# A change to a kernel

A Trainium2 kernel in raw Bass. Each change is traced through the code before it is run; then its result is given, and at the end why.

## The inputs

From the reference program:

~~~python
D_MODEL = 1024
BATCH = 1
SEQ = 256
DEPTH = 1
N_FOX_HEADS = 8
FOX_HEAD_DIM = 64
FOX_WIDTH = N_FOX_HEADS * FOX_HEAD_DIM
N_DIFF_HEADS = 4
DIFF_QK_DIM = 64
DIFF_V_DIM = 2 * DIFF_QK_DIM
DIFF_QK_WIDTH = N_DIFF_HEADS * 2 * DIFF_QK_DIM
DIFF_WIDTH = N_DIFF_HEADS * DIFF_V_DIM
MIX_WIDTH = FOX_WIDTH + DIFF_WIDTH
IN_SIZES = (FOX_WIDTH, FOX_WIDTH, FOX_WIDTH, N_FOX_HEADS,
            DIFF_QK_WIDTH, DIFF_QK_WIDTH, DIFF_WIDTH)
IN_WIDTH = sum(IN_SIZES)
IN_SPLITS = tuple(int(v) for v in np.cumsum(IN_SIZES)[:-1])
ROPE_THETA = 500000.0
ROPE_DIM = DIFF_QK_DIM // 4
D_FF = 2816
FFN_RESIDUAL_WEIGHT = 0.5
Q_BLOCK = 128
RMS_EPS = 1e-6
HG_HEADS = 8
HG_DK = 128
HG_DV = 128
HG_WIDTH = HG_HEADS * HG_DK
HG_CHUNK = 64
AT_HEADS = 8
AT_DH = 128
AT_WIDTH = AT_HEADS * AT_DH
MOBA_BLOCK = 256
MOBA_TOPK = 3
Q_CHUNK = 16
REL_BUCKETS = 32
REL_MAX_DIST = 128
D_FF_2 = -(-8 * D_MODEL // (3 * 256)) * 256
N_BRANCH = 2
NORM_EPS = 1e-6
IN_COLS = sum(IN_SIZES_2)
def setup_inputs(seed=0):
    out = dict(first_inputs(seed))
    for name, value in second_inputs(seed + 1).items():
        if name != "x":
            out[name + "_2"] = value
    return out
def setup_inputs(seed=0):
    import zlib
    import numpy as np
    out = dict(_drawn_inputs(seed))
    spreads = {}
    factors = {'ffn1_post_g': 3.858,
     'mix_post_g': 3.547,
     'fox_forget_b': 8.0,
     'diff_lambda_q1': 8.0,
     'diff_subln_g': 4.626,
     'ffn2_pre_g': 5.476,
     'ffn2_post_g': 7.928,
     'attn_norm_g_2': 5.625,
     'hg_out_norm_g_2': 8.0,
     'q_norm_g_2': 8.0,
     'k_norm_g_2': 8.0,
     'rel_bias_table_2': 5.003,
     'ffn_norm_g_2': 5.363}
    for name, (base, spread) in spreads.items():
        noise = np.random.default_rng([zlib.crc32(name.encode()), seed]).standard_normal(out[name].shape)
        drawn = base * np.exp(spread * noise) if base else spread * noise
        out[name] = __import__('jax').numpy.asarray(drawn.astype(out[name].dtype))
    for name, factor in factors.items():
        out[name] = (out[name] * factor).astype(out[name].dtype)
    return out
~~~

## The kernel

This version passes the check below. Parts that the changes do not touch are left out, as marked.

~~~python
from contextlib import ExitStack
import numpy as np
import concourse.bass as bass
from concourse import mybir
F32 = mybir.dt.float32
F32R = mybir.dt.float32r
BF16 = mybir.dt.bfloat16
U8 = mybir.dt.uint8
ALU = mybir.AluOpType
ACT = mybir.ActivationFunctionType
AX = mybir.AxisListType.X
P = 128
S = 256
TT = S // P
D = 1024
KT = D // P
# ... lines 17 to 19 left out
BLK = 512
RING = 3
PIECE = 2048
# ... lines 23 to 33 left out
FQ, FK, FV, DQ, DK, DV, MIX = (512 * n for n in range(7))
# ... lines 35 to 39 left out
N_WIN = N_FFN1 + FFN_PIECES
N_WOUT = N_WIN + 12
N_FFN2 = N_WOUT + 4
N_WIN2 = N_FFN2 + FFN_PIECES
# ... lines 44 to 49 left out
TURN_AFTER = {T_WOUT: N_WOUT, T_WOUT2: N_WAT}
# ... lines 51 to 53 left out
C_ID, C_TRI, C_ONES, C_MASK, C_COS, C_SIN, C_SAME = 0, 128, 256, 384, 512, 528, 544
C_END = 608
HG_FIRST, HG_LEAD, MOBA_FIRST = 24, 3, 56
HG_STEPS = (8, 6, 6)
HG_PIECES = 8
MOBA_Q_SQUARES = [44, 48]
WIN_GROUPS = [1, 0]
# ... lines 61 to 67 stand in the diff
HALF = 64
QX, QY, QZ, QN = 0, 48, 80, 96
HG_BANK_USES = TT * (1 + N_RADIX)
R_LAM, R_FB, R_END = 0, 256, 264
G_TURN, G_QG, G_KG, G_GAM, G_END = 0, 72, 73, 74, 90
def constants():
    c = np.zeros((P, C_END), np.float32)
# ... lines 75 to 97 left out
def per(ap, m):
    n = ap.shape[1]
    return ap.rearrange("p (k o) -> p k o", o=1).to_broadcast([ap.shape[0], n, m])
def build(nc, x_d, wg_d, wu_d, wd_d, win_d, wout_d, win2_d, whg_d, wat_d, wout2_d,
          fixed_d, rows_d, post_d, bias_parts_d, level_d, out_d, row_d, skew_d):
    with ExitStack() as ctx:
# ... lines 104 to 112 left out
        raw = sb("raw", [P, RING, PIECE])
        whi = sb("whi", [P, RING, PIECE], F32R)
        wlo = sb("wlo", [P, RING, PIECE], F32R)
# ... lines 116 to 123 left out
        proj = sb("proj", [P, TT, PROJ])
# ... lines 125 to 153 left out
        den = sb("den", [P, 4])
        rden = sb("rden", [P, 12])
# ... lines 156 to 173 left out
        def heads(ap, n):
            return ap.rearrange("p (h n) -> p h n", h=n)
# ... lines 176 to 180 left out
        raw_in = [sem(f"raw_in{s}") for s in range(RING)]
        hi_ready, lo_ready, piece_used = sem("hi_ready"), sem("lo_ready"), sem("piece_used")
# ... lines 183 to 206 left out
        rden_ready, ratio_ready, mixed = sem("rden_ready"), sem("ratio_ready"), sem("mixed")
# ... lines 208 to 210 left out
        pT_full, pT_a, pT_d, pv_done, o_out = sem("pT_full"), sem("pT_a"), sem("pT_d"), sem("pv_done"), sem("o_out")
# ... lines 212 to 221 left out
        for f in (N_FFN1, N_FFN2, N_FFN3):
            EXTRA[f + FFN_PIECES - 1] = 0
        for n in (N_WIN, N_FFN2, N_WIN2, N_FFN3):
            EXTRA[n], EXTRA[n + 1] = 1, 2
        extra_hi = [proj_rounded[:, 0, TOEP:TOEP + PIECE], proj_rounded[:, 0, 4096:4096 + PIECE],
                    proj_rounded[:, 1, 4096:4096 + PIECE]]
        extra_lo = [proj_rounded[:, 1, TOEP:TOEP + PIECE], proj_rounded[:, 0, 4096 + PIECE:4096 + 2 * PIECE],
                    proj_rounded[:, 1, 4096 + PIECE:4096 + 2 * PIECE]]
        def split_weights(k):
# ... lines 231 to 236 stand in the diff
                former -= RING
            return former
        block = ctx.enter_context(nc.Block())
        def landed(k, r):
            return 32 * (k // RING + (1 if k % RING == 2 else 0)) + 32 * r
        turned = acc[:, 1, :, :]
        def pair(p):
# ... lines 244 to 253 left out
            return score_banks(p)[:, h, S:S + P] if p < 8 else early(p)[:, h * P:(h + 1) * P]
        def late_both(p):
            return score_banks(p)[:, :, 0:S] if p < 8 else heads(late(p), 2)
        def early_both(p):
            return score_banks(p)[:, :, S:S + P] if p < 8 else heads(early(p), 2)
        def o_place(p, h, t):
            return gu[:, 1 - t, 0:P]
        def fox_place(p):
# ... lines 262 to 268 stand in the diff
            return (acc[:, 0, :, :], tp)[b]
        def total(m, t, b):
            return wout_banks(b)[:, t, :] if m == 1 else acc[:, t, b, :]
        def laid(p, h0):
            q = 4 * h0 + 4 + sum(MOBA_BEHIND) * (p % 4)
            out = []
            for n in MOBA_BEHIND if p % 4 < 3 else MOBA_LAST:
# ... lines 276 to 288 left out
        def win_place(b, t):
            if b < 3:
                return proj[:, t, DQ + b * BLK:DQ + (b + 1) * BLK]
# ... lines 292 to 294 left out
        fox_q, fox_k = (heads(proj[:, t, FOX_TURNED:FOX_TURNED + 4 * S], 4) for t in range(TT))
# ... lines 296 to 298 left out
        decay_parts = heads(decay_words.bitcast(BF16), 3)
        aug_words = [heads(proj[:, t, FOX_AUG:FOX_AUG + 4 * P], 4) for t in range(TT)]
        aug_q, aug_k = (heads(proj[:, t, FOX_AUG:FOX_AUG + 4 * P].bitcast(BF16), 4) for t in range(TT))
# ... lines 302 to 317 left out
        def turned_place(u, t, h):
            if u in (T_WHG, T_WOUT2):
                return [heads(proj_rounded[:, t, col + h * BLK:col + (h + 1) * BLK], 4) for col in (HF, HG)]
# ... lines 321 to 337 left out
        for name in ("pre0", "post0", "pre1", "diff", "post1", "pre2", "post2", "pre3", "moba_q", "moba_k", "hg",
# ... lines 339 to 341 left out
            elif name in ("moba_q", "moba_k"):
# ... lines 343 to 359 left out
        ACC_AFTER = [N_WIN, N_FFN2, N_WIN2, N_FFN3, N_END]
# ... lines 361 to 379 left out
            return attnT[:, 1, 4 * t:4 * t + 4, :].rearrange("p h n -> p (h n)")
        def product_n(r, t):
            return TT * (r + 1) + t + 1
        def decayed(t):
            return proj[:, t, AV:AV + D]
        def in_blocks(ap, m):
            return ap.rearrange("p (h b n) -> p h b n", h=16, n=4 * m)
# ... lines 387 to 398 stand in the diff
            def gate_or_up(w, k, r, c):
                dst = raw[:, k % RING, :].rearrange("p (k n) -> p k n", k=KT)
                load(k, r, [(dst[:, 4 * a:4 * a + 4, :],
                             w.rearrange("(k p) n -> p k n", p=P)[:, 4 * a:4 * a + 4, bass.ds(c * FC, FC)])
                            for a in range(2)])
            def down(f, k, r, c):
                dst = raw[:, k % RING, :].rearrange("p (k n) -> p k n", k=2)
                load(k, r, [(dst[:, w, :], wd_d[f][bass.ds(c * FC + w * P, P), :]) for w in range(2)])
            def x_part(t, h):
                sp.dma_start(x[:, t, h * BLK:(h + 1) * BLK], x_d[t * P:(t + 1) * P, h * BLK:(h + 1) * BLK])\
                  .then_inc(x_in[2 * t + h], 16)
            def half_piece(j, a):
                dst = raw[:, j, :].rearrange("p (k n) -> p k n", k=4)
                for w, m in enumerate((wg_d[0], wu_d[0])):
                    sp.dma_start(dst[:, 2 * a:2 * a + 2, w * FC:(w + 1) * FC],
# ... lines 414 to 424 left out
            def ffn(f, n0):
# ... lines 426 to 431 left out
                if f == 0:
                    sp.dma_start(fixed[:, G_END + P:], fixed_d[:, G_END + P:]).then_inc(fixed_in, 16)
                gate_or_up(wu_d[f], n0 + 3, 0, 1)
                down(f, n0 + 4, 0, 0)
                with sp.Fori(2, NC - 1) as c:
# ... lines 437 to 444 left out
            def wide(w, k, r, col, j):
                dst = raw[:, k % RING, :].rearrange("p (k n) -> p k n", k=4)
                src = w.rearrange("(k p) n -> p k n", p=P)
                load(k, r, [(dst[:, 2 * a:2 * a + 2, :], src[:, 4 * j + 2 * a:4 * j + 2 * a + 2, bass.ds(col, BLK)])
# ... lines 449 to 456 left out
            def post_gain(m):
                if m:
                    sp.wait_ge(x_half, 2 * TT * m)
                else:
                    sp.wait_ge(dve_setup, 1)
                sp.dma_start(post[:, :], post_d[m:m + 1, :].to_broadcast([P, D])).then_inc(post_in, 16)
# ... lines 463 to 469 left out
            two_blocks(wout_d, N_WOUT, [(0, 1), (1, 1), (0, 0), (1, 0)])
            ffn(1, N_FFN2)
# ... lines 472 to 477 left out
            with sp.Fori(2, 6) as i:
# ... lines 479 to 483 left out
            for t in range(TT):
                for b in range(2):
                    for c in range(2 if t and b else 1):
                        sp.wait_ge(x_half, bank_n(4, t, b) + c)
                        at = slice(b * BLK + c * S, b * BLK + (c + 1) * S) if t and b else slice(b * BLK, (b + 1) * BLK)
                        sp.dma_start(out_d[t * P:(t + 1) * P, at], x[:, t, at]).then_inc(out_in, 16)
            sp.wait_ge(out_in, 16 * (2 * TT + 1))
        @block.tensor
        def _(pe):
            def three(out, hi, lo, w_hi, w_lo, start, stop, after_first=None):
                pe.matmul(out, hi, w_hi, start=start, stop=False)
                if after_first is not None:
                    after_first()
                pe.matmul(out, hi, w_lo, start=False, stop=False)
                return pe.matmul(out, lo, w_hi, start=False, stop=stop)
            def half(k, r, banks, j, t, u=None, tiles=range(4), first_j=0, after_first=None):
                if t == 0 and tiles[0] == 0:
                    pe.wait_ge(lo_ready, k + 1 + 3 * r)
                w_hi, w_lo = (w.rearrange("p (k n) -> p k n", k=4) for w in split_weights(k))
                for a in tiles:
                    hi, lo = stationary(u, t, j, a)
                    mm = three(banks[:, t, :], hi, lo,
                               w_hi[:, a, :], w_lo[:, a, :], start=j == first_j and a == 0, stop=j != first_j and a == 3,
# ... lines 507 to 527 left out
            def turn_by_rows(banks, a, src):
                for n in range(2):
                    at = slice(64 * n, 64 * n + 64)
# ... lines 531 to 553 left out
            def first_block():
# ... lines 555 to 568 left out
                def product(j, t, a, rests=None):
                    w_hi, w_lo = (w.rearrange("p (k n) -> p k n", k=4)[:, a, :] for w in split_weights(j))
                    hi, lo = (place[:, a, :] for place in turned_place(u, t, j))
                    pe.matmul(gu[:, t, :], hi, w_hi, start=j == 0 and a == 0, stop=False)
                    pe.matmul(gu[:, t, :], lo, w_hi, start=False, stop=False)
                    if rests is not None:
                        pe.wait_ge(*rests)
                    return pe.matmul(gu[:, t, :], hi, w_lo, start=False, stop=j == 1 and a == 3)
# ... lines 577 to 597 left out
                pe.wait_ge(hi_ready, 1)
                product(0, 0, 3, rests=(lo_ready, 1))
# ... lines 600 to 607 left out
                pe.wait_ge(hi_ready, 2)
                product(1, 0, 2, rests=(lo_ready, 2))
# ... lines 610 to 634 left out
            def ffn(f, n0, u_next):
# ... lines 636 to 652 left out
                def features(k, r, banks):
                    pe.wait_ge(lo_ready if k != n0 + 2 else hi_ready, k + 1 + 3 * r)
                    w_hi, w_lo = (w.rearrange("p (k n) -> p k n", k=KT) for w in split_weights(k))
# ... lines 656 to 659 left out
                    if k == n0 + 2:
                        pe.wait_ge(lo_ready, k + 1)
# ... lines 662 to 666 left out
                def down(k, r, hT, first, t, ends=False):
                    if t == 0:
                        pe.wait_ge(lo_ready, k + 1 + 3 * r)
                    w_hi, w_lo = (w.rearrange("p (k n) -> p k n", k=2) for w in split_weights(k))
# ... lines 671 to 677 left out
                def last_down(k, t):
                    if t == 0:
                        pe.wait_ge(lo_ready, k + 1)
                    w_hi, w_lo = (w.rearrange("p (k n) -> p k n", k=2) for w in split_weights(k))
# ... lines 682 to 783 left out
            def turn_weights(p):
# ... lines 785 to 791 left out
                if pair(p)[0] == 0:
# ... lines 793 to 797 left out
                    pe.wait_ge(rden_ready, p + 1)
# ... lines 799 to 810 left out
            def values(p):
# ... lines 812 to 814 left out
                if kind == 0:
# ... lines 816 to 827 left out
                    mm.then_inc(pv_done, 1)
# ... lines 829 to 841 left out
                mm.then_inc(pv_done, 1)
# ... lines 843 to 845 left out
            def diff_and_fox():
# ... lines 847 to 881 left out
                for p in range(4, 8):
# ... lines 883 to 896 left out
                    products(FOX_BEHIND[p][1])
# ... lines 898 to 908 left out
            def two_heads(n):
# ... lines 910 to 913 left out
                elif n == 7:
                    pe.wait_ge(rstd_row, 3)
                elif n:
                    pe.wait_ge(head_sum, 2 * n - 4)
                pe.wait_ge(lo_ready, k + 1)
                w_hi, w_lo = (w.rearrange("p (k n) -> p k n", k=KT) for w in split_weights(k))
                for a in range(2):
                    for i in range(KT):
                        both = act_in[:, i, :, :].rearrange("p a n -> p (a n)")
                        pe.matmul(banks[:, a, :], w_hi[:, i, a * P:(a + 1) * P], both, start=i == 0, stop=False)
                for a in range(2):
                    for i in range(KT):
                        mm = pe.matmul(banks[:, a, 0:S], w_lo[:, i, a * P:(a + 1) * P], act_in[:, i, 0, :],
                                       start=False, stop=i == KT - 1)
                    mm.then_inc(piece_used if a else head_full, 1)
            def hg_diagonal(t):
# ... lines 930 to 933 left out
                for h in range(8):
                    for a in range(2):
                        at = slice(a * HALF, (a + 1) * HALF)
# ... lines 937 to 939 left out
            def hg_four(r, t):
# ... lines 941 to 943 left out
                for h in range(8):
                    for a in range(2):
                        at = slice(a * HALF, (a + 1) * HALF)
# ... lines 947 to 1018 left out
            half(N_WOUT + 1, 0, wout_banks(1), 1, 0, tiles=[2, 3], first_j=1)
            half(N_WOUT + 1, 0, wout_banks(1), 1, 1, first_j=1)
            pe.wait_ge(fox_lo_ready, 3)
            half(N_WOUT + 2, 0, wout_banks(0), 0, 0, tiles=[0, 1, 2], first_j=1)
            pe.wait_ge(fox_lo_ready, 4)
            half(N_WOUT + 2, 0, wout_banks(0), 0, 0, tiles=[3], first_j=1).then_inc(acc_bank, 1)
            half(N_WOUT + 3, 0, wout_banks(1), 0, 0, first_j=1).then_inc(acc_bank, 1)
            half(N_WOUT + 2, 0, wout_banks(0), 0, 1, first_j=1)
            half(N_WOUT + 3, 0, wout_banks(1), 0, 1, tiles=[0], first_j=1)
            turn_x_half(T_FFN2, 0)
            half(N_WOUT + 3, 0, wout_banks(1), 0, 1, tiles=[1], first_j=1)
            turn_x_half(T_FFN2, 1)
            half(N_WOUT + 3, 0, wout_banks(1), 0, 1, tiles=[2, 3], first_j=1)
            start_block(T_FFN2, N_FFN2, gu)
            ffn(1, N_FFN2, T_WIN2)
# ... lines 1034 to 1109 left out
            start_block(T_FFN3, N_FFN3, gu)
            ffn(2, N_FFN3, None)
        @block.scalar
        def _(act):
            def hi(k, r=0):
                act.wait_ge(raw_in[k % RING], landed(k, r))
                if isinstance(r, int) and k >= RING and k not in EXTRA:
# ... lines 1117 to 1123 stand in the diff
                for i in which:
                    f = turn_n(u) + i
                    act.wait_ge(turn_scaled, scaled_n(f))
                    act.activation(turned_place(u, *FILLS[u][i])[0], heads(tmp[:, f % 2, :], 4), ACT.Copy)\
                       .then_inc(act_hi_ready, 1)
            def x_sums(m, t):
                if m:
# ... lines 1131 to 1143 left out
            def norms_between(m, u, n1):
# ... lines 1145 to 1147 left out
                if u in (T_WIN, T_WIN2):
                    hi(n1 + 2)
# ... lines 1150 to 1155 left out
                if u in (T_FFN2, T_FFN3):
                    hi(n1 + 2)
# ... lines 1158 to 1162 left out
            def ffn(f, n0, n1):
# ... lines 1164 to 1176 left out
                def hidden(c, a):
                    act.wait_ge(h_ready, h0 + 2 * c + 1 + a)
                    act.activation(hT_hi[:, a, :], hid[:, a, :], ACT.Copy).then_inc(hT_hi_ready, 1)
# ... lines 1180 to 1190 left out
                act.activation(row, turned_rstd, ACT.Copy).then_inc(rstd_row, 1)
                act.wait_ge(hT_full, 3 * f + 1)
                act.activation(hT_hi[:, :, :], turned_hid, ACT.Copy).then_inc(hT_hi_ready, 1)
# ... lines 1194 to 1212 left out
                if n1 is not None:
                    hi(n1)
                edge_silu(last - 2, NC - 1, 1)
                for t in range(TT):
                    if t and n1 is not None:
                        hi(n1 + 1)
                    act.wait_ge(hT_full, 3 * f + 2 + t)
                    act.activation(last_hT(act_hi, t), heads(gu[:, t, 0:S], 2), ACT.Copy).then_inc(hT_hi_ready, 1)
            def evac(g, used, dst):
                act.wait_ge(piece_used, used)
                src = block_banks(g)[:, 0, :]
                act.activation(dst, heads(src, 8) if len(dst.shape) == 3 else src, ACT.Copy, scale=rstd[:, 0:1])\
# ... lines 1225 to 1230 left out
            def next_hi(n0, g0, h):
                if h % 2:
                    hi(n0 + h // 2 + RING)
            def after(n0, g0, h):
                block_out(n0, g0, h)
                next_hi(n0, g0, h)
            def q_out(p):
                kind, i = pair(p)
                act.wait_ge(qkT_full, p + 1)
                if kind == 1:
                    act.activation(q_sb[:, 0, :], turned[:, 0, 0:S], ACT.Copy, scale=FOX_SCALE).then_inc(qT_ready, 1)
                elif kind == 0:
                    act.activation(fox_q[:, i, :], turned[:, 0, 0:S], ACT.Copy, scale=FOX_SCALE).then_inc(qT_ready, 1)
                else:
                    act.activation(q_sb[:, :, :], heads(turned[:, 0, :], 2), ACT.Copy,
                                   scale=cols[:, G_QG:G_QG + 1]).then_inc(qT_ready, 1)
            def exps(p):
                act.wait_ge(nmax_ready, p + 1)
                if p:
                    act.wait_ge(pT_full, p)
                    act.wait_ge(rden_ready, p)
                src = logits(p)
                if pair(p)[0]:
                    n = 4 * (p % 2)
                    for r, part in enumerate((late_half, early_half)):
                        cols = slice(S, 3 * P) if r else slice(0, S)
                        for h in range(2):
                            at = 2 * r + h
                            ins = act.activation(e_sb[:, h, cols], part(p, h) if p < 8 else src[:, h, cols], ACT.Exp,
                                                 bias=nmx[:, n + at:n + at + 1], accum_out=den[:, at:at + 1])
# ... lines 1261 to 1263 left out
                for h in range(2):
                    act.activation(e_sb[:, h, 0:S], late_half(p, h), ACT.Exp, bias=nmx[:, n + h:n + h + 1],
                                   accum_out=den[:, h:h + 1])
                    last = act.activation(e_sb[:, h, S:3 * P], early_half(p, h), ACT.Exp,
                                          bias=nmx[:, n + 2 + h:n + 3 + h], accum_out=den[:, 2 + h:3 + h])
                last.then_inc(exp_done, 1)
            def fox_hi(p):
                act.wait_ge(o_out, p + 1)
                act.activation(heads(act_hi[:, p - 4, :], 2), fox_scaled(p), ACT.Copy).then_inc(fox_hi_ready, 1)
            def weights_out(p):
                act.wait_ge(pT_full, p + 1)
                if p:
                    act.wait_ge(pv_done, p)
                n = (4 * P, S, 3 * P)[pair(p)[0]]
                to = pT_sb if pair(p)[0] else fox_pT
                act.activation(to[:, 0, 0:n], turned[:, 0, 0:n], ACT.Copy).then_inc(pT_a, 1)
            def diff_and_fox():
                def first_out(p):
                    n = 6 * (p % 2)
                    act.wait_ge(pv_done, p + 1)
                    act.wait_ge(rden_ready, p + 1)
                    act.activation(proj[:, 0, MIX + BLK + p * P:MIX + BLK + (p + 1) * P], o_place(p, 0, 0), ACT.Copy,
                                   scale=rden[:, n + 2:n + 3]).then_inc(o_first, 1)
                def squares(i):
                    act.wait_ge(o_out, i + 1)
                    act.wait_ge(o_first, i + 1)
                    for t in range(TT):
                        src = proj[:, t, MIX + BLK + i * P:MIX + BLK + (i + 1) * P]
# ... lines 1292 to 1295 left out
                next_hi(N_WIN, 0, 11)
# ... lines 1297 to 1301 left out
                next_hi(N_WIN, 0, 13)
# ... lines 1303 to 1307 left out
                next_hi(N_WIN, 0, 15)
# ... lines 1309 to 1314 left out
                next_hi(N_WIN, 0, 17)
# ... lines 1316 to 1321 left out
                next_hi(N_WIN, 0, 19)
                squares(3)
                q_out(5)
                exps(4)
                next_hi(N_WIN, 0, 21)
                fills(T_WOUT, 0)
                block_out(N_WIN, 0, 23)
# ... lines 1329 to 1342 stand in the diff
                act.activation(attn_hi(p - 8), heads(gu[:, 0, :], 2), ACT.Copy).then_inc(attn_hi_ready, 1)
            def attention_between(p0, n0, g0, h0):
                block_out(n0, g0, h0 - 1)
                q_out(p0)
                next_hi(n0, g0, h0 - 1)
                for p in range(p0, p0 + 4):
                    here = [halves(q) for q in laid(p, h0)]
# ... lines 1350 to 1352 left out
                    if p < p0 + 3:
                        next_hi(n0, g0, first)
                    block_out(n0, g0, last)
                    weights_out(p)
                    if p == p0 + 3:
                        next_hi(n0, g0, first)
                    next_hi(n0, g0, last)
                    for h in here[1]:
                        block_out(n0, g0, h)
                        if p < p0 + 3:
                            next_hi(n0, g0, h)
# ... lines 1364 to 1371 left out
            def first_hi(j, a, n):
                cut = slice(a * BLK, (a + n) * BLK)
                act.wait_ge(part_in[2 * j + a // 2], 32)
                act.activation(split_weights(j)[0][:, cut], raw[:, j, cut], ACT.Copy)\
                   .then_inc(hi_ready if a + n == 4 else part_hi, 1)
            def first_turned(i, *tiles):
                for a in tiles:
# ... lines 1379 to 1382 left out
                    ins = act.activation(first_place(i, a)[0], first_bank(i, a), ACT.Copy, scale=first_gain(i, a))
                    ins.then_inc(act_hi_ready if a == 3 else tile_hi, 1)
            def row_from_bank():
                act.wait_ge(row_product, 1)
                act.activation(proj[0:8, 0, 0:S], gu[0:8, 1, 0:S], ACT.Copy).then_inc(row_copied, 1)
            def first_setup():
# ... lines 1389 to 1392 left out
                act.activation(fgw_split[:, :, 0, :], fgw[:, :, :], ACT.Copy).then_inc(act_setup, 1)
# ... lines 1394 to 1434 left out
            hi(N_FFN2)
            hi(N_FFN2 + 1)
            norms_between(1, T_FFN2, N_FFN2)
            ffn(1, N_FFN2, N_WIN2)
# ... lines 1439 to 1445 left out
            act.activation(head_row, tp[:, 0, 0:S], ACT.Copy).then_inc(rstd_row, 1)
            for n in range(HG_PIECES):
                hi(N_WIN2 + 7 + n)
                if n < 4:
                    for i in (2 * n, 2 * n + 1):
                        z = heads(head_sums_at[:, i % 2, :], 2)
# ... lines 1452 to 1465 left out
            def spread(r, t):
# ... lines 1467 to 1471 left out
                for i, at in ((1, QY), (0, QX), (2, QZ)):
                    n = (3 - i) * m
                    place = hg_queries(t)[:, :, at:at + n * HALF // (4 * m)].rearrange("p h (b n) -> p h b n", n=n)
                    ins = act.activation(place[:, :, :, 0:m], q[:, :, :, (i + 1) * m:(i + 2) * m], ACT.Copy)
# ... lines 1476 to 1491 left out
            def unpack(t):
                act.wait_ge(hg_copied, product_n(N_RADIX - 1, t))
                for a in range(2):
                    at = slice(a * HALF, (a + 1) * HALF)
                    ins = act.activation(attnT[at, 2 * t, :, at], heads(packed(t)[at, :], 8), ACT.Copy)
# ... lines 1497 to 1499 left out
            for t in range(TT):
                act.activation(attnT[0:HALF, 2 * t, :, HALF:P], heads(acc[t * HALF:(t + 1) * HALF, 0, 0, :], 8), ACT.Copy)\
# ... lines 1502 to 1511 left out
            act.activation(attnT[:, 1, :, :], heads(acc[:, 0, :, :].rearrange("p b n -> p (b n)"), 8), ACT.Copy)\
# ... lines 1513 to 1530 left out
            for h in left:
                next_hi(N_WIN2, 6, h)
# ... lines 1533 to 1554 left out
        def _(pool):
            steps = [0]
            def link(ins):
                steps[0] += 1
                ins.then_inc(pool_step, 1)
                pool.wait_ge(pool_step, steps[0])
            def norm(name, tile=None):
                for m, t, col, n, inv in norms:
# ... lines 1563 to 1573 left out
                    link(pool.tensor_scalar(ms[:, 0:n], sums[:, col:col + n], inv, EPS, ALU.mult, ALU.add))
# ... lines 1575 to 1589 left out
            link(pool.memset(mhalf[:, :], -0.5))
# ... lines 1591 to 1597 left out
            link(pool.memset(aug_q, -1.0))
            link(pool.memset(aug_k, 1.0))
# ... lines 1600 to 1603 left out
            for t in range(TT):
                qk = proj[:, t, DQ:DQ + D].rearrange("p (g n) -> p g n", g=16)
# ... lines 1606 to 1612 left out
                link(pool.tensor_tensor(part[3], x1, s, ALU.mult))
                pool.tensor_tensor(x1, part[0], part[1], ALU.subtract)
                link(pool.tensor_tensor(x2, part[2], part[3], ALU.add))
# ... lines 1616 to 1619 left out
            for n in range(2):
                link(pool.tensor_copy(decay_parts[:, n, :], whole))
                link(pool.tensor_tensor(decay_rest[n], whole, decay_parts[:, n, :], ALU.subtract))
                whole = decay_rest[n]
            link(pool.tensor_copy(decay_parts[:, 2, :], whole))
# ... lines 1625 to 1641 left out
            for t in range(TT):
                for r in range(N_RADIX):
# ... lines 1644 to 1646 left out
                    link(pool.tensor_tensor(end[:, :, 1:2], f[:, :, 2:3], f[:, :, 3:4], ALU.mult))
                    link(pool.tensor_tensor(end[:, :, 0:1], f[:, :, 1:2], end[:, :, 1:2], ALU.mult))
                    ins = pool.tensor_tensor(whole, f[:, :, 0:1], end[:, :, 0:1], ALU.mult)
                    if r < N_RADIX - 1:
                        link(ins)
# ... lines 1652 to 1659 left out
            for t in range(TT):
                v = heads(proj[:, t, AK:AK + D], 8)
                ins = pool.tensor_tensor(v, v, per(rstd[:, 42 + 8 * t:50 + 8 * t], P), ALU.mult)
# ... lines 1663 to 1665 left out
            for t in range(TT):
                pool.dma_start(heads(proj[:, t, HI:HI + D], 8),
# ... lines 1668 to 1672 left out
        @block.vector
        def _(dve):
            steps = [0]
            def link(ins):
                steps[0] += 1
                ins.then_inc(dve_step, 1)
                dve.wait_ge(dve_step, steps[0])
# ... lines 1680 to 1692 stand in the diff
                dve.wait_ge(turn_full, f + 1)
                if f >= 2:
                    dve.wait_ge(act_lo_ready, f - 1)
                at = G_TURN + 8 * u + 4 * FILLS[u][i][1]
                dve.tensor_tensor(heads(tmp[:, f % 2, :], 4), heads(fill_bank(u, i), 4),
                                  per(cols[:, at:at + 4], P), ALU.mult).then_inc(turn_scaled, 1)
            def fill_rest(u, i):
                f = turn_n(u) + i
                dve.wait_ge(act_hi_ready, f + 1)
                hi, rest = turned_place(u, *FILLS[u][i])
                dve.tensor_tensor(rest, heads(tmp[:, f % 2, :], 4), hi.bitcast(F32), ALU.subtract)\
                   .then_inc(act_lo_ready, 1)
            def fills(u, *which):
                for first in which[::2]:
                    for i in (first, first + 1):
                        fill_scaled(u, i)
                    for i in (first, first + 1):
                        fill_rest(u, i)
            def fill_by_halves(u, *which):
                for i in which:
                    fill_scaled(u, i)
                    fill_rest(u, i)
# ... lines 1715 to 1734 left out
                                             op0=ALU.mult, op1=ALU.add).then_inc(x_half, 1)
            def residual(j, t, b):
                await_bank(dve, j, t, b)
                dve.tensor_tensor(columns(x, t, b), columns(x, t, b), acc[:, t, b, :], ALU.add).then_inc(x_half, 1)
            def norms_between(m, u, n1):
                if m == 3:
                    residual(m, 0, 0)
# ... lines 1742 to 1753 stand in the diff
                    residual(m, 1, 1)
                else:
                    gained(m, 1, 0)
                    fill_scaled(u, 1)
                    mean(m, 1)
                    gained(m, 1, 1)
                    fill_rest(u, 1)
                    postnorm(m, 1)
                fill_by_halves(u, 2, 3)
                lo(n1 + 2)
            def ffn(f, n0, n1):
# ... lines 1765 to 1788 left out
                def hidden(c, a):
                    dve.wait_ge(hT_hi_ready, t0 + 2 * c + a)
                    dve.tensor_tensor(hT_lo[:, a, :], hid[:, a, :], hT_hi[:, a, :].bitcast(F32), ALU.subtract).then_inc(hT_lo_ready, 1)
                product(0, 0)
                product(0, 1)
                lo(n0 + 3)
                lo(n0 + 4)
# ... lines 1796 to 1798 left out
                dve.tensor_tensor(hT_lo[:, :, :], turned_hid, hT_hi[:, :, :].bitcast(F32), ALU.subtract)                   .then_inc(hT_lo_ready, 1)
                if f == 0:
                    first_setup()
                lo(n0 + 5)
                for a in range(2):
                    up_parts(n0 + 3, 0, 1, a)
                lo(n0 + 6)
                for a in range(2):
                    hidden(1, a)
                lo(n0 + 7)
                with dve.Fori(2, NC - 1) as c:
                    for a in range(2):
                        gate_parts(n0 + 5, c - 2, c, a)
                    lo(n0 + 8, c - 2)
                    lo(n0 + 9, c - 2)
# ... lines 1814 to 1817 left out
                    lo(n0 + 10, c - 2)
                lo(n0 + 3 * NC - 1)
                product(NC - 1, 0)
                if n1 is not None:
                    lo(n1)
                product(NC - 1, 1)
                for t in range(TT):
                    dve.wait_ge(hT_hi_ready, t0 + 2 * NC - 2 + t)
                    dve.tensor_tensor(last_hT(act_lo, t), heads(gu[:, t, 0:S], 2), last_hT(act_hi, t).bitcast(F32),
                                      ALU.subtract).then_inc(hT_lo_ready, 1)
            def evac(g, used, dst):
                dve.wait_ge(piece_used, used)
                src = block_banks(g)[:, 1, :]
                dve.tensor_scalar(dst, heads(src, 8) if len(dst.shape) == 3 else src, rstd[:, 1:2], None, ALU.mult)\
# ... lines 1832 to 1837 left out
            def next_lo(n0, g0, h):
                j = h // 2
                if h % 2:
                    lo(n0 + j + RING)
# ... lines 1842 to 1844 left out
            def k_out(p):
# ... lines 1846 to 1849 left out
                elif kind == 0:
                    dve.tensor_copy(fox_k[:, i, :], turned[:, 1, 0:S]).then_inc(kT_ready, 1)
                else:
                    dve.tensor_scalar(k_sb[:, :, :], heads(turned[:, 1, :], 2), cols[:, G_KG:G_KG + 1], None, ALU.mult)\
                       .then_inc(kT_ready, 1)
            def maxima(p):
                dve.wait_ge(scores_done, p + 1)
                lt, el = late_both(p), early_both(p)
                if p >= 8:
                    if p >= 10:
                        dve.wait_ge(exp_done, p - 1)
                    i, dst = p - 8, logits(p)
                    b = [heads(proj[:, t, HI + i * S:HI + (i + 1) * S], 2) for t in range(TT)]
                    for t in range(TT):
                        dve.scalar_tensor_tensor(out=dst[:, :, t * P:(t + 1) * P], in0=lt[:, :, t * P:(t + 1) * P],
                                                 scalar=MOBA_SCALE, in1=b[t], op0=ALU.mult, op1=ALU.add)
                    dve.scalar_tensor_tensor(out=dst[:, :, S:3 * P], in0=el, scalar=MOBA_SCALE, in1=b[1],
                                             op0=ALU.mult, op1=ALU.add).then_inc(logits_ready, 1)
                    dve.wait_ge(logits_ready, i + 1)
                    lt, el = dst[:, :, 0:S], dst[:, :, S:3 * P]
# ... lines 1870 to 1876 left out
            def weights_out(p):
                dve.wait_ge(pT_full, p + 1)
                if p:
                    dve.wait_ge(pv_done, p)
# ... lines 1881 to 1885 left out
            def late_reciprocals(p):
                n = 6 * (p % 2)
                dve.wait_ge(late_exp, mixed_n(p) + 1)
                dve.reciprocal(rden[:, n:n + 2], den[:, 0:2]).then_inc(late_rden, 1)
                dve.wait_ge(late_rden, mixed_n(p) + 1)
            def normed_weights(p):
                n = 6 * (p % 2)
                late_reciprocals(p)
                for h in range(2):
                    e = e_sb[:, h, 0:S]
                    ins = dve.tensor_scalar(e, e, rden[:, n + h:n + h + 1], None, ALU.mult)
                ins.then_inc(mixed, 1)
                dve.wait_ge(exp_done, p + 1)
                dve.reciprocal(rden[:, n + 2:n + 4], den[:, 2:4]).then_inc(rden_ready, 1)
                dve.wait_ge(rden_ready, p + 1)
                for h in range(2):
                    e = e_sb[:, h, S:3 * P]
                    ins = dve.tensor_scalar(e, e, rden[:, n + 2 + h:n + 3 + h], None, ALU.mult)
                ins.then_inc(mixed, 1)
            def mix(p):
                n = 6 * (p % 2)
                late_reciprocals(p)
                mix_rows(n + 4, den[:, 0:1], rden[:, n + 1:n + 2], slice(0, S), 2 * p + 1)
                dve.wait_ge(exp_done, p + 1)
                dve.reciprocal(rden[:, n + 2:n + 4], den[:, 2:4]).then_inc(rden_ready, 1)
                dve.wait_ge(rden_ready, p + 1)
                mix_rows(n + 5, den[:, 2:3], rden[:, n + 3:n + 4], slice(S, 3 * P), 2 * p + 2)
            def mix_rows(at, den1, rden2, cols, count):
                ratio = rden[:, at:at + 1]
                dve.scalar_tensor_tensor(out=ratio, in0=den1, scalar=lam[:, 5:6], in1=rden2, op0=ALU.mult, op1=ALU.mult)                   .then_inc(ratio_ready, 1)
                dve.wait_ge(ratio_ready, count)
# ... lines 1917 to 1924 stand in the diff
                                  ALU.subtract).then_inc(fox_lo_ready, 1)
            def output(p):
                kind, i = pair(p)
                if kind == 2:
                    dve.wait_ge(attn_hi_ready, i + 1)
                    dve.tensor_tensor(attn_lo(i), heads(gu[:, 0, :], 2), attn_hi(i).bitcast(F32), ALU.subtract)\
                       .then_inc(o_out, 1)
                    return
                if kind == 0:
                    dve.wait_ge(pv_done, p + 1)
                    dve.wait_ge(pT_a, p + 1)
                    dve.tensor_tensor(fox_scaled(p), fox_place(p), fox_pT[:, :, 3 * P:4 * P], ALU.mult).then_inc(o_out, 1)
                    return
                dve.wait_ge(pv_done, p + 1)
                n = 6 * (p % 2)
                dve.wait_ge(rden_ready, p + 1)
                dve.tensor_scalar(proj[:, 1, MIX + BLK + i * P:MIX + BLK + (i + 1) * P], o_place(p, 0, 1), rden[:, n:n + 1],
                                  None, ALU.mult).then_inc(o_out, 1)
            def diff_and_fox():
                def normed(i):
                    dve.wait_ge(rstd_ready, norm_n("diff", i))
                    for t in range(TT):
                        d = proj[:, t, MIX + BLK + i * P:MIX + BLK + (i + 1) * P]
# ... lines 1948 to 1957 left out
                output(0)
                maxima(1)
                half_lo(N_WIN + 9, 0)
                mix(1)
                weights_out(1)
                half_lo(N_WIN + 9, 1)
                k_out(2)
                output(1)
                block_out(N_WIN, 0, 15)
                maxima(2)
                half_lo(N_WIN + 10, 0)
                mix(2)
                weights_out(2)
                half_lo(N_WIN + 10, 1)
                k_out(3)
                output(2)
# ... lines 1974 to 1976 left out
                half_lo(N_WIN + 11, 0)
                mix(3)
                weights_out(3)
                half_lo(N_WIN + 11, 1)
                k_out(4)
                output(3)
# ... lines 1983 to 1987 left out
                half_lo(N_WOUT, 0)
                fill_scaled(T_WOUT, 0)
                fill_scaled(T_WOUT, 1)
                fox_reciprocals(4)
                half_lo(N_WOUT, 1)
                block_out(N_WIN, 0, 23)
                fill_rest(T_WOUT, 0)
                weights_out(4)
                maxima(5)
                k_out(6)
                output(4)
                fill_rest(T_WOUT, 1)
                fox_reciprocals(5)
                half_lo(N_WOUT + 1, 0)
                weights_out(5)
                maxima(6)
# ... lines 2004 to 2021 stand in the diff
                k_out(p0)
                also(p0 - 1)
                put_off = [h0 - 1]
                for p in range(p0, p0 + 4):
                    here = [[h for h in halves(q) if h % 2] for q in laid(p, h0)]
                    maxima(p)
                    pieces = [n0 + h // 2 + RING for h in put_off]
                    for k in pieces:
                        half_lo(k, 0)
# ... lines 2031 to 2034 left out
                    for k in pieces:
                        half_lo(k, 1)
# ... lines 2037 to 2043 left out
                    output(p)
# ... lines 2045 to 2051 left out
            def first_lo(j, a, n):
                cut = slice(a * BLK, (a + n) * BLK)
                if a + n == 4:
                    dve.wait_ge(hi_ready, j + 1)
                else:
                    dve.wait_ge(part_hi, a + 1 if j == 0 else 4)
                w_hi, w_lo = split_weights(j)
                dve.tensor_tensor(w_lo[:, cut], raw[:, j, cut], w_hi[:, cut].bitcast(F32), ALU.subtract)\
                   .then_inc(lo_ready if a + n == 4 else part_lo, 1)
            def first_rest(i, *tiles):
                for a in tiles:
# ... lines 2063 to 2067 left out
                    ins = dve.scalar_tensor_tensor(out=rest, in0=first_bank(i, a), scalar=first_gain(i, a),
                                                   in1=hi.bitcast(F32), op0=ALU.mult, op1=ALU.subtract)
                    ins.then_inc(act_lo_ready if a == 3 else tile_lo, 1)
            def first_setup():
# ... lines 2072 to 2077 left out
                dve.tensor_tensor(fgw_split[:, :, 1, :], fgw[:, :, :], fgw_split[:, :, 0, :].bitcast(F32), ALU.subtract)\
                   .then_inc(dve_setup, 1)
                g = cols[:, G_TURN + 8 * T_WOUT + 4:G_TURN + 8 * T_WOUT + 8]
                link(dve.tensor_scalar(g, g, 1.0 - LAM_INIT, None, ALU.mult))
# ... lines 2082 to 2093 left out
            fill_scaled(T_FFN1, 2)
            first_lo(1, 0, 2)
            fill_rest(T_FFN1, 2)
            fill_scaled(T_FFN1, 3)
            first_lo(1, 2, 2)
            fill_rest(T_FFN1, 3)
            lo(2)
# ... lines 2101 to 2109 left out
            link(dve.tensor_tensor(lb[:, 0, :], g0, g1, ALU.max))
            dve.tensor_tensor(lb[:, 1, :], g0, lb[:, 0, :], ALU.subtract)
            dve.tensor_tensor(lb[:, 2, :], g1, lb[:, 0, :], ALU.subtract).then_inc(lb_in, 1)
# ... lines 2113 to 2118 left out
            for t in range(TT):
                ins = dve.scalar_tensor_tensor(out=lf[:, 2, t, :], in0=tp[:, 0, P * t + 8:P * t + 16],
                                               scalar=rstd[:, t:t + 1], in1=rows[:, R_FB:R_FB + 8], op0=ALU.mult, op1=ALU.add)
            link(ins)
            for t in range(TT):
                ins = dve.scalar_tensor_tensor(out=lf[:, 1, t, :], in0=tp[:, 0, P * t:P * t + 8],
                                               scalar=rstd[:, t:t + 1], in1=lf[:, 2, t, :], op0=ALU.mult, op1=ALU.add)
            link(ins)
# ... lines 2127 to 2129 left out
            link(dve.tensor_tensor(lb[:, 5, :], lb[:, 3, :], lb[:, 4, :], ALU.add))
            link(dve.reciprocal(lb[:, 0, :], lb[:, 5, :]))
            link(dve.tensor_tensor(lb[:, 6, :], lb[:, 3, :], lb[:, 0, :], ALU.mult))
            dve.tensor_scalar(lb[:, 7, :], lb[:, 6, :], -1.0, 1.0, ALU.mult, ALU.add)
            dve.wait_ge(lam_exp, 1)
            link(dve.tensor_tensor(lam[:, 4:5], lam[:, 2:3], lam[:, 3:4], ALU.subtract))
            dve.tensor_scalar(lam[:, 5:6], lam[:, 4:5], -1.0, -LAM_INIT, ALU.mult, ALU.add)
            dve.wait_ge(gate_log, 2)
            dve.scalar_tensor_tensor(out=lf[:, 0, :, :], in0=lf[:, 1, :, :], scalar=0.0, in1=lf[:, 4, :, :],
                                     op0=ALU.min, op1=ALU.subtract).then_inc(log_f_ready, 1)
# ... lines 2140 to 2145 left out
            lo(N_WOUT + 3)
            lo(N_FFN2)
            norms_between(1, T_FFN2, N_FFN2)
            ffn(1, N_FFN2, N_WIN2)
            norms_between(2, T_WIN2, N_WIN2)
            dve.wait_ge(rstd_ready, norm_n("pre3", 1))
            for b in range(2):
                lo(N_WIN2 + 3 + 2 * b)
                evac(6 + b, N_WIN2 + 2 + 2 * b, proj[:, 1, HI + b * BLK:HI + (b + 1) * BLK])
                lo(N_WIN2 + 4 + 2 * b)
            def summed(i):
# ... lines 2157 to 2163 left out
                elif i >= 10:
# ... lines 2165 to 2174 left out
            def query(i):
                dve.wait_ge(head_sum, 9 + i)
                dve.scalar_tensor_tensor(out=head_places(proj, HQ, i), in0=heads(head_sums_at[:, i % 2, :], 2), scalar=HG_SCALE,
                                         in1=heads(head_row, 2), op0=ALU.mult, op1=ALU.mult).then_inc(hg_q0, 1)
            for n in range(HG_PIECES):
# ... lines 2180 to 2188 left out
                if n < HG_PIECES - 1:
                    lo(N_WIN2 + 7 + n)
# ... lines 2191 to 2237 left out
            def keep_diagonal(t):
                dve.wait_ge(hg_prod, t + 1)
                dve.tensor_tensor(heads(packed(t), 8), heads(tp[:, t, :], 8),
# ... lines 2241 to 2256 left out
            def square_sums(name, t):
                dve.wait_ge(head_squares, head_n(name, t) - head_n("diff", 3))
                at = {"moba_q": 26, "moba_k": 42, "hg": 10}[name] + 8 * t
                dve.tensor_reduce(sums[:, at:at + 8], heads(xs[:, t, :], 8), AX, ALU.add).then_inc(head_sums, 1)
# ... lines 2261 to 2296 left out
            for t in range(TT):
                dve.wait_ge(rstd_ready, norm_n("moba_q", t))
                v = heads(proj[:, t, AQ:AQ + D], 8)
                ins = dve.tensor_tensor(v, v, per(rstd[:, 26 + 8 * t:34 + 8 * t], P), ALU.mult)
# ... lines 2301 to 2304 left out
            for t in range(TT):
                dve.wait_ge(rstd_ready, norm_n("hg", t))
                dve.tensor_tensor(heads(proj[:, t, HQ:HQ + D], 8), heads(acc[:, t, :, :].rearrange("p b n -> p (b n)"), 8),
                                  per(rstd[:, 10 + 8 * t:18 + 8 * t], P), ALU.mult).then_inc(hg_out, 1)
# ... lines 2309 to 2415 left out
~~~

## The check

Each version is built for the chip and then run in the instruction-level simulator with its race detector on. The run must end, and the outputs must be finite and agree with the reference within bounds. A version can fail by a data race, a semaphore race, a deadlock, NaN or inf, wrong values, a read of memory that it has not written, or a refusal by the build. The simulator fills memory that was never written with NaN and refuses most reads of bytes that still belong to an earlier tile.

## Change 1, to the kernel above

~~~diff
--- before.py
+++ after.py
@@ -61,7 +61,7 @@
 DIFF_FROM, DIFF_LEAD, DIFF_BEHIND = 12, (4, 2), (6, 1, 2)
 FOX_LEAD = (3, 3)
 MOBA_BEHIND, MOBA_LAST = (9, 2, 3), (9, 2, 0)
-FOX_BEHIND = {4: (2, 1), 5: (2, 1), 6: (1, 1), 7: (0, 0)}
+FOX_BEHIND = {4: (2, 1), 5: (2, 1), 6: (2, 0), 7: (0, 0)}
 BY_B, BY_J = [(0, 0), (0, 1), (1, 0), (1, 1)], [(0, 0), (1, 0), (0, 1), (1, 1)]
 RADIX = [1, 4, 16]
 N_RADIX = len(RADIX)
@@ -231,6 +231,10 @@
             if k in EXTRA:
                 return extra_hi[EXTRA[k]], extra_lo[EXTRA[k]]
             return whi[:, k % RING, :], wlo[:, k % RING, :]
+        def raw_place(k):
+            if k in (N_FFN2, N_FFN2 + 1):
+                return proj[:, k - N_FFN2, DQ:DQ + PIECE]
+            return raw[:, k % RING, :]
         def slot_former(k):
             former = k - RING
             while former in EXTRA:
@@ -262,7 +266,7 @@
             return score_banks(p)[:, :, 3 * P:4 * P]
         fox_pT = proj[:, :, FOX_WEIGHTS:FOX_WEIGHTS + BLK]
         def fox_rden(p):
-            return proj[:, p % 2, MIX:MIX + S]
+            return proj[:, p % 2, MIX + BLK:MIX + BLK + S]
         def fox_scaled(p):
             return heads(dec_sb[:, p % 2, 0:S], 2)
         def wout_banks(b):
@@ -387,12 +391,14 @@
         @block.sync
         def _(sp):
             def load(k, r, parts):
-                if k >= RING:
+                if k in (N_FFN2, N_FFN2 + 1):
+                    sp.wait_ge(pv_done, 4)
+                elif k >= RING:
                     sp.wait_ge(lo_ready, k - RING + 1 + 3 * r)
                 for dst, src in parts:
                     sp.dma_start(dst, src).then_inc(raw_in[k % RING], 16)
             def gate_up(f, k, r, c, j):
-                dst = raw[:, k % RING, :].rearrange("p (k n) -> p k n", k=4)
+                dst = raw_place(k).rearrange("p (k n) -> p k n", k=4)
                 load(k, r, [(dst[:, :, w * FC:(w + 1) * FC],
                              m.rearrange("(k p) n -> p k n", p=P)[:, 4 * j:4 * j + 4, bass.ds(c * FC, FC)])
                             for w, m in enumerate((wg_d[f], wu_d[f]))])
@@ -1117,7 +1123,7 @@
                     act.wait_ge(piece_used, slot_former(k) + 1 + 3 * r)
                 elif k >= RING and k not in EXTRA:
                     act.wait_ge(piece_used, k - RING + 1 + 3 * r)
-                act.activation(split_weights(k)[0], raw[:, k % RING, :], ACT.Copy).then_inc(hi_ready, 1)
+                act.activation(split_weights(k)[0], raw_place(k), ACT.Copy).then_inc(hi_ready, 1)
             def fills(u, *which):
                 if u in TURN_AFTER:
                     act.wait_ge(piece_used, TURN_AFTER[u])
@@ -1329,14 +1335,14 @@
                 fills(T_WOUT, 1)
                 for p in range(4, 8):
                     weights_out(p)
+                    if p == 4:
+                        next_hi(N_WIN, 0, 23)
                     if p < 6:
                         q_out(p + 2)
                     if p < 7:
                         exps(p + 1)
                     else:
                         hi(N_WOUT + 3)
-                    if p == 4:
-                        next_hi(N_WIN, 0, 23)
                     fox_hi(p)
             def rounded_out(p):
                 act.wait_ge(pv_done, p + 1)
@@ -1680,13 +1686,20 @@
             def lo(k, r=0):
                 dve.wait_ge(hi_ready, k + 1 + 3 * r)
                 w_hi, w_lo = split_weights(k)
-                dve.tensor_tensor(w_lo, raw[:, k % RING, :], w_hi.bitcast(F32), ALU.subtract).then_inc(lo_ready, 1)
+                dve.tensor_tensor(w_lo, raw_place(k), w_hi.bitcast(F32), ALU.subtract).then_inc(lo_ready, 1)
             def half_lo(k, b):
                 dve.wait_ge(hi_ready, k + 1)
                 w_hi, w_lo = (w[:, b * PIECE // 2:(b + 1) * PIECE // 2] for w in split_weights(k))
                 ins = dve.tensor_tensor(w_lo, raw[:, k % RING, b * PIECE // 2:(b + 1) * PIECE // 2], w_hi.bitcast(F32),
                                         ALU.subtract)
                 if b:
+                    ins.then_inc(lo_ready, 1)
+            def tiles_lo(k, a, n):
+                dve.wait_ge(hi_ready, k + 1)
+                cut = slice(a * BLK, (a + n) * BLK)
+                w_hi, w_lo = (w[:, cut] for w in split_weights(k))
+                ins = dve.tensor_tensor(w_lo, raw_place(k)[:, cut], w_hi.bitcast(F32), ALU.subtract)
+                if a + n == 4:
                     ins.then_inc(lo_ready, 1)
             def fill_scaled(u, i):
                 f = turn_n(u) + i
@@ -1742,12 +1755,20 @@
                     residual(m, 0, 1)
                     lo(n1 + 1)
                 else:
-                    lo(n1 + 1)
+                    if m == 1:
+                        tiles_lo(n1 + 1, 0, 2)
+                    else:
+                        lo(n1 + 1)
                     gained(m, 0, 0)
                     mean(m, 0)
                     gained(m, 0, 1)
                     postnorm(m, 0)
-                fill_by_halves(u, 0)
+                fill_scaled(u, 0)
+                if m == 1:
+                    tiles_lo(n1 + 1, 2, 1)
+                fill_rest(u, 0)
+                if m == 1:
+                    tiles_lo(n1 + 1, 3, 1)
                 if m == 3:
                     residual(m, 1, 0)
                     fill_by_halves(u, 1)
@@ -1917,8 +1938,10 @@
                 dve.scalar_tensor_tensor(out=e_sb[:, 0, cols], in0=e_sb[:, 1, cols], scalar=ratio, in1=e_sb[:, 0, cols],
                                          op0=ALU.mult, op1=ALU.add).then_inc(mixed, 1)
             def fox_reciprocals(p):
+                n = 6 * (p % 2)
                 dve.wait_ge(exp_done, p + 1)
-                dve.reciprocal(heads(fox_rden(p), 4), per(den[:, :], 64)).then_inc(rden_ready, 1)
+                link(dve.reciprocal(rden[:, n:n + 4], den[:, :]))
+                dve.tensor_copy(heads(fox_rden(p), 4), per(rden[:, n:n + 4], 64)).then_inc(rden_ready, 1)
             def fox_lo(p):
                 dve.wait_ge(fox_hi_ready, p - 3)
                 dve.tensor_tensor(heads(act_lo[:, p - 4, :], 2), fox_scaled(p), heads(act_hi[:, p - 4, :].bitcast(F32), 2),
@@ -2004,18 +2027,18 @@
                 k_out(7)
                 output(5)
                 fox_lo(4)
+                half_lo(N_WOUT + 1, 1)
                 fox_reciprocals(6)
-                half_lo(N_WOUT + 1, 1)
                 maxima(7)
                 weights_out(6)
+                fox_lo(5)
+                half_lo(N_WOUT + 2, 0)
                 output(6)
-                fox_lo(5)
                 fox_reciprocals(7)
-                half_lo(N_WOUT + 2, 0)
                 weights_out(7)
+                half_lo(N_WOUT + 2, 1)
+                output(7)
                 fox_lo(6)
-                output(7)
-                half_lo(N_WOUT + 2, 1)
                 fox_lo(7)
             def attention_between(p0, n0, g0, h0, also=lambda p: None):
                 block_out(n0, g0, h0 - 1)
~~~

### Trace

1. Hunks in order.
 - `FOX_BEHIND[6]` goes from (1, 1) to (2, 0): placement of PE products.
 - `raw_place(k)`: N_FFN2 and N_FFN2+1 move from `raw` to `proj[:, 0 or 1, DQ:DQ+2048]`.
 - `fox_rden` moves from `MIX` to `MIX+BLK`.
 - `load`: these two pieces wait `pv_done` 4, not `lo_ready`; they still increment `raw_in[k % RING]`.
 - `gate_up`, `hi` and `lo` use `raw_place`.
 - ACT: `next_hi(N_WIN, 0, 23)` runs before `q_out(6)`.
 - DVE: `tiles_lo` is new; `lo(n1+1)` for m == 1 is split 2+1+1 around fill 0.
 - `fox_reciprocals` goes through `rden[:, n:n+4]`, then a copy.
 - The DVE tail for p = 5..7 is reordered.

2. `FOX_BEHIND`: the printed pairs sum to 3+3+2+0 = 8 before and 3+3+2+0 = 8 after. The count is kept, and only one product moves from the second place to the first. The piece that product needs is in left-out PE lines. On DVE, `half_lo(N_WOUT + 1, 1)` also moves ahead of `fox_reciprocals(6)`, which supplies piece N_WOUT+1 sooner.

3. Range of `raw_place`: DQ = 1536, so it covers 1536..3584, which is DQ, DK, DV and MIX..MIX+BLK. The split places of these pieces are `proj_rounded` columns 4096..8192, which are different columns. Old `fox_rden` sat at 3072..3328, inside the new range; new `fox_rden` sits at 3584..3840, just outside. Diff values use DV in `values(p)`, p = 0..3. `pv_done` 4 comes from p = 3's last product, and MATMULs complete in program order, so the PE reads of diff q, k and v are over. Where FOX_TURNED, FOX_AUG and FOX_WEIGHTS lie is left out.

4. New `fox_rden` overlaps diff outputs 0 and 1 (`MIX + BLK + i * P`). Are these still read? Their last use should be the turn for T_WOUT. DVE runs `fill_scaled(T_WOUT, 0)` and `(T_WOUT, 1)`, each with `dve.wait_ge(turn_full, f + 1)`, before `fox_reciprocals(4)`. Those two waits put the turns of both token tiles before the write.

5. The `raw_in` semaphores: does dropping the `lo_ready` wait leave their counts clean? N_FFN2 = N_WOUT+4, so modulo 3 it shares a semaphore with N_WOUT+1, and N_FFN2+1 shares with N_WOUT+2. Each load issues two DMAs of 16, which is 32. `hi(N_WOUT+1)` does `act.wait_ge(raw_in[k % RING], landed(k, r))`. Before the change, load N_FFN2 waited `lo_ready` ≥ N_WOUT+2. That value needs the low part of N_WOUT+1, hence `hi(N_WOUT+1)`, hence the completed wait on the semaphore.

6. Now the load needs SP program order and `pv_done` ≥ 4. The load before it, N_WOUT+3, waits `lo_ready` ≥ N_WOUT+3-3+1 = N_WOUT+1, the low part of N_WOUT only. DVE gives that at `half_lo(N_WOUT, 1)`, right after `fox_reciprocals(4)`, which waits `exp_done` 5. By then `pv_done` 4 is long met, since `output(3)` waited for it.

7. Does that point imply that ACT has passed `hi(N_WOUT+1)`? ACT order: `q_out(5)`, `exps(4)`, `next_hi(N_WIN, 0, 21)`. With h = 21, k = N_WIN+10+3 = N_WIN+13 = N_WOUT+1. `exps(4)` raises `exp_done` before that `hi`. `half_lo(N_WOUT, 1)` needs `hi_ready` ≥ N_WOUT+1, given by `hi(N_WOUT)` in `next_hi(N_WIN, 0, 19)`. `fill_scaled(T_WOUT, 0)` and `(T_WOUT, 1)` wait `turn_full` and DVE's own `act_lo_ready`, not ACT's fill copies. So none of these waits covers `hi(N_WOUT+1)`.

8. Numbers: let the semaphore stand at V-32 before load N_WOUT+1, with ACT waiting for V. Part 0 may have given 16 and part 1 only some of its 16. SP may already have issued N_WOUT+3 and then N_FFN2, whose two DMAs add up to 32 more. ACT's wait for V can then be met by N_FFN2's increments while part 1 of N_WOUT+1 is not all in `raw`. The Trainium skill's page on DMA describes this: two DMAs in flight that share one semaphore let a wait pass early, and completion is not FIFO per issuing engine. SP's issue order therefore does not close it.

9. The second piece is looser. Load N_FFN2+1 follows at once on `pv_done` 4, and its partner wait is `hi(N_WOUT+2)`, run on ACT at p == 4 after `weights_out(4)`. Moving `next_hi(N_WIN, 0, 23)` ahead of `q_out(6)` makes that wait earlier but adds no order with SP. Could an SP wait hide between `two_blocks` and the first `gate_up`? Lines 426 to 431 and the body of `two_blocks` are left out. The printed `load` carries the only visible wait, and the hunk replaced it.

10. The moved `next_hi`: `hi(N_WOUT+2)` writes `whi` of a slot last used by N_WOUT-1. `fills(T_WOUT, ...)` already waited `piece_used` N_WOUT, so the earlier place cannot block on PE.

11. `fox_reciprocals`: n is 0 or 6, so n+4 ≤ 10 of the 12 columns in `rden`. `link` waits for the reciprocal before the copy reads it. The older ACT read of `rden[:, 8:9]` in `first_out(3)` increments `o_first` 4, which `squares(3)` waits for ahead of `exps(4)`; the `exp_done` wait therefore follows it. Both operands are SBUF on DVE.

12. DVE tail: `dec_sb` slot 0 goes to p = 4, 6 and slot 1 to p = 5, 7. `fox_lo(4)` precedes `output(6)`, and `fox_lo(5)` now precedes `output(6)` too, hence `output(7)`. Each `fox_lo` waits `fox_hi_ready`, so ACT's read is done before reuse; DVE's own read in `fox_lo(4)` or `fox_lo(5)` is covered by the `link` wait in `fox_reciprocals(6)` or `fox_reciprocals(7)`, which stands between it and `output(6)` or `output(7)`. `output(7)` before `fox_lo(6)` touches the other slot. `output(7)` needs ACT's `weights_out(7)`, which follows `fox_hi(6)`; that needs `o_out` 7, given by `output(6)` earlier. No cycle shows.

13. `tiles_lo(n1+1, ...)`: cuts 0..1024, 1024..1536 and 1536..2048 cover 2048, and only the last (3+1 == 4) increments `lo_ready`. ACT runs `hi(N_FFN2 + 1)` ahead of `norms_between(1, ...)`, so its `hi_ready` wait is met. For m other than 1, `fill_scaled` plus `fill_rest` equals the old `fill_by_halves(u, 0)`.

14. Weighing: values, counts and slot reuse look sound where printed. The fault is in steps 6 to 9: loads N_FFN2 and N_FFN2+1 increment `raw_in` semaphores on which ACT may still be waiting for N_WOUT+1 and N_WOUT+2. The missing order holds for the whole printed program, so a detector that goes by order should report it whatever the timing. A read of half-landed `raw` would be a consequence of the same gap. The forecast is a semaphore race, with doubt left for an unseen SP wait.

Verdict before the run: it fails with a semaphore race (chance of passing: 22 in 100).

### Result

The version failed with a semaphore race.

~~~text
SemaphoreRace: SP (I-186) increments semaphore 119:raw_in1 from 480 to 496 and is not ordered after Activation (I-4521)'s wait for it >= 480, which can be met by SP (I-177) (incremented it to 464), SP (I-178) (incremented it to 480) and also by SP (I-178) (incremented it to 480) and this update: on hardware the wait may pass after either.
~~~

## Trying a fix

Steps 7 and 8 found it: ACT's wait for 480 is `hi(N_WOUT+1)`, SP I-177 and I-178 are its load, and I-186 starts load N_FFN2. SP needs the former piece's `hi_ready`; the branch in `load` also mends N_FFN2+1, the slip of step 9.

~~~diff
--- before.py
+++ after.py
@@ -394,4 +394,5 @@
                 if k in (N_FFN2, N_FFN2 + 1):
                     sp.wait_ge(pv_done, 4)
+                    sp.wait_ge(hi_ready, k - RING + 1)
                 elif k >= RING:
                     sp.wait_ge(lo_ready, k - RING + 1 + 3 * r)
~~~

`hi(k - RING)` raises `hi_ready` to k - RING + 1 after its own wait on `raw_in`, so both early loads now come after the waits they could have met. ACT needs only earlier loads to get there, so no cycle shows. The `pv_done` wait still guards `proj`. What remains is a fault in `proj` or in the reordered tail that the first message hid, since several column places are left out. Chance of passing: 84 in 100.

The patched version passed the check.

The run confirms the cure for the first piece's race; not run on a chip. The wait before load N_FFN2+1 was not tested alone. The patch gives up starting these loads before the former piece's hi copy; a semaphore of its own for each of these two loads, with ACT's counts changed to match, would be another cure, not tried. "ACT needs only earlier loads" is too strong: on the way ACT also waits for DVE and PE, as `exps(4)` does for `nmax_ready`. That there is no deadlock is shown by the passing run. "I-177 and I-178 are its load" rests on left-out piece numbers.

## Why change 1 failed

An increment that a wait did not count is safe when it is ordered after that wait, or after the increments that the wait counted; here it followed neither. Before the change load N_FFN2 waited for `lo_ready` >= N_WOUT+2, which kept the order, because that low part follows ACT's wait. The Trainium skill's DMA page gives the hazard: two DMAs on one semaphore can fill its count early, so a chip could copy a partly landed `raw`.

The trace in hindsight. The forecast was right, and steps 6 to 8 decided it. The result settles step 9's doubt for the first piece: no unseen SP wait covers it. For N_FFN2+1 the message names no pair, though the patched version orders it too. Step 4 rested on left-out lines, since `FILLS` and the turns are not printed; step 3 left open where FOX_TURNED, FOX_AUG and FOX_WEIGHTS lie. The patched version keeps both placements unchanged, and its simulator pass found no fault there.

To carry over. When a load moves to a new buffer but keeps its old completion semaphore, check that the wait put in place of the buffer's reuse wait still orders its increments after the consumer's wait for the previous load on that semaphore, or after the increments which that wait counted.
